# A change to a kernel

A Trainium2 kernel in raw Bass. Each change is traced through the code before it is run; then its result is given, and at the end why.

## The inputs

From the reference program:

~~~python
D_MODEL = 1024
BATCH = 1
SEQ = 512
DEPTH = 1
CONV_WIDTH = D_MODEL
CONV_TAPS = 3
POOL_WIDTH = D_MODEL
POOL_WINDOWS = (2, 4, 8, 16)
N_POOL_GROUPS = len(POOL_WINDOWS)
POOL_GROUP = POOL_WIDTH // N_POOL_GROUPS
N_BRANCHES = 2
IN_COLS = 3 * CONV_WIDTH + POOL_WIDTH + N_BRANCHES * D_MODEL
PEER_HEADS = 8
N_KEYS = 128
N_EXPERTS = N_KEYS * N_KEYS
PEER_TOPK = 16
QUERY_DIM = 256
HALF_QUERY = QUERY_DIM // 2
TOKEN_CHUNK = 128
EPS = 1e-6
kernel_name = "hybrid_shortconv_pool_peer_block"
_drawn_inputs = setup_inputs
def setup_inputs(seed: int = 0) -> dict:
    key = jax.random.key(seed)
    ks = jax.random.split(key, 18)
    f32 = jnp.float32
    L, D = DEPTH, D_MODEL
    nrm = lambda k, shape, sc: (jax.random.normal(k, shape, f32) * sc)
    return {
        "x": jax.random.normal(ks[0], (BATCH, SEQ, D), f32),
        "norm_mix_g": 1.0 + nrm(ks[1], (L, D), 0.02),
        "w_in": nrm(ks[2], (L, D, IN_COLS), D ** -0.5),
        "conv_w": nrm(ks[3], (L, CONV_TAPS, CONV_WIDTH), CONV_TAPS ** -0.5),
        "w_conv_out": nrm(ks[4], (L, CONV_WIDTH, D), CONV_WIDTH ** -0.5),
        "pool_w": nrm(ks[5], (L, N_POOL_GROUPS, POOL_GROUP, POOL_GROUP), POOL_GROUP ** -0.5),
        "pool_scale": 1.0 + nrm(ks[6], (L, POOL_WIDTH), 0.02),
        "w_pool_out": nrm(ks[7], (L, POOL_WIDTH, D), POOL_WIDTH ** -0.5),
        "w_out": nrm(ks[8], (L, D, D), D ** -0.5),
        "norm_ffn_g": 1.0 + nrm(ks[9], (L, D), 0.02),
        "w_query": nrm(ks[10], (L, D, PEER_HEADS * QUERY_DIM), D ** -0.5),
        "sub_keys": nrm(ks[11], (L, PEER_HEADS, 2, N_KEYS, HALF_QUERY), HALF_QUERY ** -0.5),
        "expert_u": nrm(ks[12], (L, N_EXPERTS, D), D ** -0.5),
        "expert_v": nrm(ks[13], (L, N_EXPERTS, D), 0.5),
        "norm_final_g": 1.0 + nrm(ks[14], (D,), 0.02),
    }
def setup_inputs(seed=0):
    import zlib
    import numpy as np
    out = dict(_drawn_inputs(seed))
    spreads = {}
    factors = {}
    for name, (base, spread) in spreads.items():
        noise = np.random.default_rng([zlib.crc32(name.encode()), seed]).standard_normal(out[name].shape)
        drawn = base * np.exp(spread * noise) if base else spread * noise
        out[name] = __import__('jax').numpy.asarray(drawn.astype(out[name].dtype))
    for name, factor in factors.items():
        out[name] = (out[name] * factor).astype(out[name].dtype)
    return out
~~~

## The kernel

This version passes the check below. Parts that the changes do not touch are left out, as marked.

~~~python
from contextlib import ExitStack
import numpy as np
import concourse.bass as bass
import concourse.mybir as mybir
F32, F32R, U32 = mybir.dt.float32, mybir.dt.float32r, mybir.dt.uint32
BF16 = mybir.dt.bfloat16
F16 = mybir.dt.float16
ALU, ACT, AX = mybir.AluOpType, mybir.ActivationFunctionType, mybir.AxisListType
P = 128
T = 512
D = 1024
NB = D // P
TAPS = 3
WINDOWS = (2, 4, 8, 16)
PAD = max(WINDOWS)
HEADS = 8
TOPK = 16
KEYS = 128
HALVES = 2 * HEADS
CHUNKS = T // P
EPS = 1e-6
X_PARTS = 4
RAW_GROUPS = 2
WARM_PRODUCTS = 24
HALF = D // 2
SLOTS = 4
ALIGN = 128
LOWEST = -3.4028234663852886e38
N_IN, N_POOL = 4 * NB, len(WINDOWS)
AT_POOL = N_IN
AT_GATE = AT_POOL + N_POOL
AT_OUT = AT_GATE + 4 * NB
AT_QUERY = AT_OUT + NB
AT_U = AT_QUERY + HALVES
AT_V = AT_U + KEYS
N_TILES = AT_V + KEYS
# ... lines 37 to 43 stand in the diff
SPREAD = P // SHARED
DU = DT - EXTRA
DENSE = slice(GT, T - EXTRA)
U_ROWS = PAIRS + EXTRA
ROW_SLOTS = 4
TOP_A, LOW_B = 4, 4
WIDE = TOP_A * TOPK
CANDS = WIDE + (TOPK - TOP_A) * LOW_B
PAIRS_OF_HEADS = HEADS // 2
ONEHOT_AT = 15
TURN_AT = 13
ROUND = 2
TOKENS_PER_ROUND = 64
ROUNDS = DT // TOKENS_PER_ROUND
PLAIN_AT = ONEHOT_AT + ROUND * ROUNDS
U_STEPS = KEYS // SLOTS
TOKENS_PER_GROUP = 4
GROUPS_PER_ROUND = TOKENS_PER_ROUND // TOKENS_PER_GROUP
MASKED = 16
MASKS = DT // MASKED
MASKS_X = -(-EXTRA // MASKED)
THREE_PARTS = MASKED * MASKS_X
MASKS_PER_ROUND = TOKENS_PER_ROUND // MASKED
BATCH = 2 * MASKED
HIGH, LOW = 8, 16
GATE_PARTS = 2
# ... lines 70 to 78 stand in the diff
def early_tile(k):
    step, b = divmod(k, len(EARLY_TILES))
# ... lines 81 to 96 stand in the diff
ROWS_V = (DOTS_TOPK + sum(DOTS_BEFORE) + ROUNDS * sum(DOTS_ROUND) + (U_STEPS - 1 - PLAIN_AT) * sum(DOTS_PLAIN))
# ... lines 98 to 105 stand in the diff
DOTS_LEFT = U_ROWS - ROWS_V
DOT_TILES = -(-2 * DOTS_LEFT // 3)
GELU_GROUP = (SLOTS + DOT_TILES - 1) // SLOTS
PIECE = 32
N_PIECES = DT // PIECE
BLOCK = 4
E2_BLOCK = BLOCK * SLOTS
G_FIRST = (2 * SLOTS - 1, SLOTS)
USES_GATE = NB
USES_OUT = USES_GATE + NB
USES_QUERY = USES_OUT + NB // SLOTS
USES_U = USES_QUERY + HALVES // SLOTS
USES_V = USES_U + U_STEPS
COL_G_MIX, COL_G_FFN, COL_SCALE, COL_CONV = 0, 8, 16, 24
COL_INV = COL_CONV + TAPS * NB
N_PARAMS = COL_INV + PAD
V_BANK = (6, 4, 0, 2)
FINAL_TILES = 3
def g_spans(block):
    first = SLOTS * (BLOCK * block - KEPT_STEPS)
    if first >= 0:
        return ((first, first + E2_BLOCK),)
    if first + E2_BLOCK <= 0:
        return ((first + KEYS, first + KEYS + E2_BLOCK),)
# ... lines 130 to 135 left out
def u_row(q):
    if EXTRA_FIRST <= q < EXTRA_END:
        return True, q - EXTRA_FIRST
    return False, q if q < EXTRA_FIRST else q - EXTRA
def ds(i, n=1):
    return bass.ds(i, n)
class MemoryMap:
    def __init__(self, nc, at):
        self.nc, self.at = nc, at
    def __call__(self, name, shape, dtype=F32):
        size = (2 if dtype in (BF16, F16) else 4) * int(np.prod(shape[1:]))
        tensor = self.nc.alloc_sbuf_tensor_at(name, shape, dtype, offset=self.at)
        self.at += -(-size // ALIGN) * ALIGN
        return tensor
class Chain:
# ... lines 151 to 155 left out
    def leave(self, passes):
        assert self.count == self.per_pass, (self.count, self.per_pass)
# ... lines 158 to 171 left out
def build(nc, x_t, params_d, w_in_d, pool_d, gate_d, w_out_d, query_d, keys_d, u_d, v_d, u_rows, gain_d, out_d,
          act_dram, g_dram, index_dram, extra_dram, x_rows_dram, early_dram):
    ctx = ExitStack()
    with ctx:
        fixed = MemoryMap(nc, -(-nc.sbuf_base // ALIGN) * ALIGN)
        h_at = fixed.at
        h_t = fixed("h_t", [P, NB, T])
        w_raw = fixed("w_raw", [P, SLOTS, D])
        w_hi = fixed("w_hi", [P, SLOTS, D], F32R)
        w_lo = fixed("w_lo", [P, SLOTS, D], F32R)
# ... lines 182 to 184 left out
        scratch_at = fixed.at
# ... lines 186 to 192 left out
        ones = fixed("ones", [P, P])
# ... lines 194 to 198 left out
        front = MemoryMap(nc, fixed.at)
# ... lines 200 to 205 left out
        in_loop = MemoryMap(nc, front.at)
# ... lines 207 to 215 left out
        gate_loop = MemoryMap(nc, front.at)
# ... lines 217 to 220 left out
        peer = MemoryMap(nc, fixed.at)
# ... lines 222 to 224 left out
        rest = MemoryMap(nc, peer.at)
# ... lines 226 to 234 left out
        xn_full = MemoryMap(nc, rest.at)("xn_full", [P, NB, T])
        rows = rest("rows", [P, ROW_SLOTS, D])
        x_tok = rest("x_tok", [P, D])
        dots = rest("dots", [P, PAIRS])
        after_topk = MemoryMap(nc, rest.at)
        masks_at = rest.at
        out_tok = after_topk("out_tok", [P, D])
# ... lines 242 to 252 left out
        x_last = MemoryMap(nc, fixed.at)("x_last", [P, D])
        small = MemoryMap(nc, masks_at + 2 * (1 + EXTRA_PARTS) * MASKED * KEYS)
        expert_last = small("expert_last", [P, PAIRS], U32)
        expert_extra = small("expert_extra", [P, EXTRA], U32)
        dots_extra = small("dots_extra", [P, EXTRA])
        extra_t = small("extra_t", [P, THREE_PARTS])
        extra_rows = expert_last[:].bitcast(F32)
        gate_x = small("gate_x", [P, EXTRA_PARTS, THREE_PARTS], BF16)
        low_hot = small("low_hot", [P, MASKED, LOW, 2], F16)
        low_hot_x = low_hot[:].bitcast(BF16)
        assert small.at <= nc.sbuf_usable_end and small.at >= max(rest.at, after_topk.at)
        beside_xn = MemoryMap(nc, xn_at)
        x_extra = [beside_xn(f"x_extra{k}", [P, NB, T])[:, :, 0:GT] for k in range(X_BUFFERS)]
        assert beside_xn.at <= scratch_at
        assert max(rest.at, after_topk.at) <= nc.sbuf_usable_end and gate_loop.at <= nc.sbuf_usable_end
        g_build = MemoryMap(nc, fixed.at)
        in_scratch = MemoryMap(nc, scratch_at)
        e1_b = in_scratch("e1_b", [P, DT], F16)
        e2_high = in_scratch("e2_high", [P, DT], F16)
        e2_low = in_scratch("e2_low", [P, DT], F16)
        gate_b = in_scratch("gate_b", [P, GATE_PARTS, DT], F16)
        assert in_scratch.at <= scratch_at + 4 * 2 * T
        e2_shifted = MemoryMap(nc, row_stat_at)("e2_shifted", [P, DT], U32)
        in_row_stat = MemoryMap(nc, row_stat_at)
        high_hot = in_row_stat("high_hot", [P, MASKED, HIGH, 2], F16)
        gated_hot = in_row_stat("gated_hot", [P, EXTRA_PARTS, MASKED, HIGH, 2], F16)
        gated_hot_x = gated_hot[:].bitcast(BF16)
        high_hot_x = high_hot[:].bitcast(BF16)
        assert in_row_stat.at <= row_stat_at + 4 * T
        mask_regions = (g_build.at, masks_at)
        masks = [MemoryMap(nc, at)(f"masks{k}", [P, 1 + GATE_PARTS, MASKED // 2, KEYS, 2], F16)
                 for k, at in enumerate(mask_regions)]
        masks_x = [MemoryMap(nc, at)(f"masks_x{k}", [P, 1 + EXTRA_PARTS, MASKED // 2, KEYS, 2], BF16)
                   for k, at in enumerate(mask_regions)]
        g_build.at += 2 * (1 + EXTRA_PARTS) * MASKED * KEYS
        g_sb = g_build("g_sb", [P, 2, KEYS, PIECE])
# ... lines 289 to 295 stand in the diff
        xn_part = MemoryMap(nc, xn_at)
        g_in = [region(f"g_in{k}", [P, N_PIECES, E2_BLOCK, PIECE])
                for k, region in enumerate((v_part, xn_part))]
        gain = xn_part("gain", [P, D])
        assert xn_part.at <= scratch_at
        a_f = v_part("a_f", [P, 2, DT])
        a_hi = v_part("a_hi", [P, SLOTS, DT], F32R)
        a_lo = v_part("a_lo", [P, SLOTS, DT], F32R)
        assert v_part.at <= peer.at
        def kept_at(k, b):
            if k == 0:
                return act_in[:, b, :]
            if k == 1:
                if b < 2:
                    return (e1, e2)[b][:].rearrange("p c h r -> p (c h r)")[:, 0:DT]
                return (gate_t, gate_rest)[b - 2][:]
            if k < KEPT_STEPS - 1:
                return kept[:, k - 2, b, :]
            return act_out[:, b, :]
        def final_sum(c, half):
            if c == 0:
                return out_tok[:, half * T:(half + 1) * T]
            return bank[V_BANK[c] + half][:]
        squares = MemoryMap(nc, xn_at)("squares", [P, NB, T])
        out_sb = MemoryMap(nc, h_at)("out_sb", [P, CHUNKS, D])
# ... lines 321 to 352 left out
        turned, turned_copied = sem("turned"), sem("turned_copied")
# ... lines 354 to 376 left out
        early_loaded = [sem(f"early_loaded{k}") for k in range(EARLY_BUFFERS)]
        early_high, early_low = sem("early_high"), sem("early_low")
        early_stored = [sem(f"early_stored{k}") for k in range(EARLY_BUFFERS)]
# ... lines 380 to 395 left out
        def _(sp):
# ... lines 397 to 401 left out
            def load_all(source, first, count, start=0):
                with sp.Fori(start // SLOTS, count // SLOTS) as i:
# ... lines 404 to 465 left out
        def _(pool):
            pool.memset(ones[:], 1.0).then_inc(consts, 1)
# ... lines 468 to 482 left out
            def load_early(k):
                pool.dma_start(early_raw[k % EARLY_BUFFERS][:], u_d[early_tile(k), :, :]
                               ).then_inc(early_loaded[k % EARLY_BUFFERS], 16)
            def store_early(k):
                pool.wait_ge(early_low, k + 2)
                pool.dma_start(early_dram[k, :, :], early_raw[k % EARLY_BUFFERS][:]
                               ).then_inc(early_stored[k % EARLY_BUFFERS], 16)
            def store_x(g):
                at = P - EXTRA + g * SHARED
                pool.dma_start(x_rows_dram[g * SHARED:(g + 1) * SHARED, :, :],
                               x_last[at:at + SHARED, :].unsqueeze(1).broadcast_to([SHARED, SPREAD, D])
# ... lines 494 to 499 left out
            for k in range(EARLY_BUFFERS):
                load_early(k)
            for k in range(N_EARLY):
                store_early(k)
                if k + EARLY_BUFFERS < N_EARLY:
                    pool.wait_ge(early_stored[k % EARLY_BUFFERS], 16 * (k // EARLY_BUFFERS + 1))
                    load_early(k + EARLY_BUFFERS)
# ... lines 507 to 511 left out
            for q in range(U_ROWS):
                if q == EXTRA_SHOWN:
                    pool.wait_ge(last_ready_index, 1)
                    pool.dma_start(index_dram, expert_last[P - EXTRA:, :]).then_inc(index_stored, 16)
# ... lines 516 to 525 left out
                if q in X_STORED:
                    store_x(X_STORED.index(q))
                if q in X_LOADED:
                    pool.wait_ge(x_rows_stored, 16 * EXTRA_GROUPS)
                    load_extra(X_LOADED.index(q))
# ... lines 531 to 544 left out
        def _(act):
            def load_root_table(count):
                act.activation(warm[:, count - 1:count], ones[:, 0:1], ACT.Sqrt).then_inc(warmed, 1)
# ... lines 548 to 550 left out
            def split_weight(n, slot, times):
# ... lines 552 to 554 left out
                act.activation(w_hi[:, slot, :], w_raw[:, slot, :], ACT.Copy).then_inc(hi_done, 1)
# ... lines 556 to 563 left out
            for j in range(NB):
                if j % (NB // X_PARTS) == 0:
                    act.wait_ge(x_loaded[j * X_PARTS // NB], 16)
                act.activation(xg_hi[j], h_t[:, j, :], ACT.Copy,
                               scale=params[:, COL_G_MIX + j:COL_G_MIX + j + 1]).then_inc(xg_h, 1)
                if j == 0:
                    act.wait_ge(half_loaded, 16)
                    act.activation(w_hi[:, 0, 0:HALF], w_raw[:, 0, 0:HALF], ACT.Copy).then_inc(half_hi, 1)
                if j == NB // 2 - 1:
                    act.wait_ge(raw_loaded[0], 16)
                    act.activation(w_hi[:, 0, HALF:], w_raw[:, 0, HALF:], ACT.Copy).then_inc(hi_done, 1)
# ... lines 575 to 581 left out
            act.activation(row_stat[:], bank[5][:], ACT.Copy).then_inc(spread_copied, 1)
            def norm_block(j):
                act.wait_ge(xn_f, j + 1)
                act.activation(xn_hi[:, j, :], scratch[:, j % 2, :], ACT.Copy).then_inc(xn_h, 1)
            def pool_hi(i):
                act.wait_ge(pf_ready, i + 1)
                act.activation(mix_hi[:, ds(i), :].rearrange("p o t -> p (o t)"), pool_f[:], ACT.Copy
                               ).then_inc(ph_ready, 1)
            def early_split(i, k):
                act.wait_ge(early_loaded[k], 16 * (i - (RAW_GROUPS - 1)))
                act.wait_ge(early_low, EARLY_BUFFERS * (i - RAW_GROUPS) + (k + 1))
                act.activation(early_hi[:], early_raw[k][:], ACT.Copy).then_inc(early_high, 1)
            def u_high(i):
                act.wait_ge(uf_ready, i + 1)
                act.activation(u_hi[:, ds(i), :].rearrange("p o t -> p (o t)"), u_f[:], ACT.Copy).then_inc(uh_ready, 1)
            for i in range(RAW_GROUPS):
                split_weight(SLOTS * i + 4, 0, i + 2)
                pool_hi(i)
                for j in range(4 * i, 2 + 6 * i):
                    norm_block(j)
                for b in range(1, SLOTS):
                    split_weight(SLOTS * i + 4 + b, b, i + 2)
                u_high(i)
                if i == 0:
                    norm_block(2)
                    norm_block(3)
            with act.Fori(RAW_GROUPS, NB) as i:
                act.wait_ge(job_done, SLOTS * i + 1)
                act.activation(p_pad[:, PAD:], bank[0][:], ACT.Copy).then_inc(p_copied, 1)
                early_split(i, 0)
                split_weight(SLOTS * i + 4, 0, i + 2)
                act.wait_ge(job_done, SLOTS * i + 2)
                act.activation(c_sb[:], bank[1][:], ACT.Copy).then_inc(c_copied, 1)
                split_weight(SLOTS * i + 5, 1, i + 2)
# ... lines 616 to 624 stand in the diff
                    j = 2 * g + jo
                    act.activation(mix_hi[:, j, :], bank[4 + 2 * (g % 2) + jo][:], ACT.Copy,
                                   scale=params[:, COL_SCALE + j:COL_SCALE + j + 1]).then_inc(mh_ready, 1)
                split_weight(AT_GATE + g, g, NB + 2)
            for k in range(EARLY_BUFFERS):
                act.wait_ge(early_stored[k], 16 * EARLY_BLOCKS)
            with act.Fori(0, NB) as i:
                for b, sig in ((0, sig_a), (1, sig_b)):
                    act.wait_ge(job_done, SLOTS * i + (AT_GATE + b + 1))
                    act.activation(sig[:], bank[b][:], ACT.Sigmoid).then_inc(sigmoids, 1)
                    split_weight(SLOTS * i + (AT_GATE + SLOTS + b), b, i + (NB + 3))
                for b in (2, 3):
                    split_weight(SLOTS * i + (AT_GATE + SLOTS + b), b, i + (NB + 3))
                act.wait_ge(gf_ready, i + 1)
                act.activation(merged_hi[:, ds(i), :], scratch[:, 0, :], ACT.Copy).then_inc(gh_ready, 1)
            load_root_table(2)
            with act.Fori(0, NB // SLOTS) as i:
                for b in range(SLOTS):
                    split_weight(SLOTS * i + (AT_OUT + SLOTS + b), b, i + (2 * NB + 3))
                    act.wait_ge(h_ready, SLOTS * i + (b + 1))
                    act.activation(scratch[:, b % 2, :], h_t[:, ds(SLOTS * i + b), :], ACT.Square).then_inc(squared, 1)
                    act.activation(xn_hi[:, ds(SLOTS * i + b), :], h_t[:, ds(SLOTS * i + b), :], ACT.Copy,
                                   scale=params[:, ds(SLOTS * i + (COL_G_FFN + b))]).then_inc(xg_h, 1)
            def copy_scores(i, b):
                act.wait_ge(scored, SLOTS * i + (b + 1))
                act.activation(scores[:, :, ds(SLOTS * i + b), :].rearrange("p c o n -> p c (o n)"),
                               bank[4 + b][:].rearrange("p (c n) -> p c n", c=CHUNKS),
                               ACT.Copy).then_inc(scores_ready, 1)
            def query_tile(i, b):
                act.wait_ge(job_done, SLOTS * i + (AT_QUERY + b + 1))
                act.activation(q_sb[:, b, :], bank[b][:], ACT.Copy).then_inc(q_ready, 1)
# ... lines 656 to 662 left out
            act.activation(row_stat[:], bank[6][:], ACT.Copy).then_inc(spread_copied, 1)
# ... lines 664 to 666 left out
            with act.Fori(1, HALVES // SLOTS - 1) as i:
# ... lines 668 to 672 left out
            for j in range(NB):
# ... lines 674 to 678 left out
                act.activation(xn_hi[:, j, DENSE], xn_full[:, j, DENSE], ACT.Copy).then_inc(xn_h, 1)
            query_tile(HALVES // SLOTS - 1, SLOTS - 1)
            copy_scores(HALVES // SLOTS - 1, SLOTS - 1)
            for k in range(2):
                act.wait_ge(x_turned, k + 1)
                act.activation(x_tok[:, k * T:(k + 1) * T], bank[4 + k][:], ACT.Copy).then_inc(x_tok_ready, 1)
# ... lines 685 to 689 left out
            def gelu_tile(step, b, early=False):
                act.wait_ge(job_done, SLOTS * step + (AT_U + b + 1))
                if early:
                    load_early(step, b)
                stored = not isinstance(step, int) or step < U_STEPS - KEPT_STEPS
                to = act_out[:, b, :]
                if not isinstance(step, int) or 0 < step < U_STEPS - KEPT_STEPS:
                    act.wait_ge(act_stored[b // 2], 16 * step)
                elif step == U_STEPS - 1:
                    act.wait_ge(act_stored[b // 2], 16 * (U_STEPS - KEPT_STEPS))
                elif not stored:
                    to = kept_at(step - (U_STEPS - KEPT_STEPS), b)
                if not stored and step < U_STEPS - 1:
                    act.activation(to[:, DU:], ones[:, 0:EXTRA], ACT.Copy).then_inc(ones_set, 1)
                    act.wait_ge(ones_set, SLOTS * (step - (U_STEPS - KEPT_STEPS)) + b + 2)
                act.activation(to[:, 0:DU], bank[b][:, DENSE], ACT.Gelu).then_inc(act_ready, 1)
                split_weight(SLOTS * step + (AT_U + SLOTS + b), b, step + (AT_U // SLOTS + 2))
                if stored and b % 2 == 1:
                    act.wait_ge(act_ready, SLOTS * step + (b + 1))
                    act.dma_start(act_dram[ds(SLOTS // 2 * step + b // 2), :, :].rearrange(
                                      "o p (b t) -> (o p) b t", b=2),
                                  act_out[:, b - 1:b + 1, 0:DU]).then_inc(act_stored[b // 2], 16)
            def copy_g(s, q, scale):
# ... lines 713 to 715 left out
                act.wait_ge(onehots_used, GROUPS_PER_ROUND * s + (SLOTS + q + 1))
                act.activation(g_sb[:, k, :, t:t + TOKENS_PER_GROUP].rearrange("p e t -> p t e"),
                               bank[4 + q % SLOTS][:].rearrange("p (t e) -> p t e", e=KEYS),
                               ACT.Copy, scale=scale).then_inc(g_copied, 1)
            def store_g(s, k):
                act.wait_ge(g_copied, GROUPS_PER_ROUND * s + (SLOTS + 8 * (k + 1)))
                act.dma_start(g_dram[:, ds(2 * s + k), :, :].rearrange("p o e t -> p (o e) t"),
                              g_sb[:, k, :, :]).then_inc(g_stored[k], 16)
            def g_round(s, last=False, midway=None, after=1):
                for b in range(ROUND * SLOTS):
                    gelu_tile(ROUND * s + (ONEHOT_AT + b // SLOTS), b % SLOTS)
                    for q in (2 * b, 2 * b + 1):
                        copy_g(s, q, 1.0 if last and q >= GROUPS_PER_ROUND - SLOTS * MASKS_X else 1.0 / GATE_SCALE)
                    if b % SLOTS == SLOTS - 1:
                        store_g(s, b // SLOTS)
                    if b == after and midway is not None:
                        midway()
            act.activation(act_out[:, :, DU:], ones[:, 0:EXTRA].unsqueeze(1).broadcast_to([P, SLOTS, EXTRA]), ACT.Copy
                           ).then_inc(ones_set, 1)
            act.wait_ge(ones_set, 1)
            gelu_tile(0, 0)
            for k in range(2):
                act.wait_ge(last_turned, k + 1)
                act.activation(x_last[P // 2:, k * T:(k + 1) * T], bank[6 + k][P // 2:, :], ACT.Copy
# ... lines 740 to 767 stand in the diff
                    gelu_tile(step, b)
            g_round(0)
            with act.Fori(1, ROUNDS - 3) as s:
                g_round(s)
            def store_extra():
                act.wait_ge(rows_used, EXTRA_END)
                act.activation(dots_extra[:], dots_extra[:], ACT.Gelu).then_inc(extra_gelu, 1)
                act.wait_ge(extra_gelu, 1)
# ... lines 776 to 782 stand in the diff
                act.wait_ge(extra_opened, 1)
                act.activation(extra_t[:, THREE_PARTS - EXTRA:], bank[TURN_BANK][:, 0:EXTRA], ACT.Copy).then_inc(extra_ready, 1)
            g_round(ROUNDS - 2, midway=open_extra, after=SLOTS)
            g_round(ROUNDS - 1, last=True)
            for step in range(PLAIN_AT, U_STEPS - 1):
                for b in range(SLOTS):
                    gelu_tile(step, b)
            def split_a(m, b):
                act.wait_ge(af_ready, m + 1)
                act.activation(a_hi[:, b, :], a_f[:, b % 2, :], ACT.Copy).then_inc(ah_ready, 1)
            for b in range(SLOTS):
                gelu_tile(U_STEPS - 1, b)
                split_a(b, b)
            def v_group(g):
                for b in range(SLOTS):
                    split_weight(SLOTS * g + (AT_V + b), b, g + (AT_V // SLOTS + 1))
                    split_a(SLOTS * g + b, b)
            gelu_dots_at = GELU_GROUP
            for g in range(1, gelu_dots_at + 1):
                v_group(g)
            for half in range(2):
                act.wait_ge(h_turned, half + 1)
                act.activation(out_tok[:, half * T:(half + 1) * T], bank[V_BANK[0] + half][:], ACT.Copy
                               ).then_inc(tok_opened, 1)
# ... lines 807 to 809 left out
            act.activation(gain[:], gain[:], ACT.Copy, scale=-0.5 / D).then_inc(gain_scaled, 1)
            with act.Fori(gelu_dots_at + 1, U_STEPS) as g:
# ... lines 812 to 816 left out
            for c in range(CHUNKS):
# ... lines 818 to 824 left out
                act.activation(row_norm[:, 1, c:c + 1], row_norm[:, 0, c:c + 1], ACT.Sqrt, scale=1.0 / D
# ... lines 826 to 828 left out
            act.activation(out_sb[:, CHUNKS - 1, 0:T], out_tok[:, 0:T], ACT.Copy,
# ... lines 830 to 833 left out
        def _(pe):
# ... lines 835 to 857 left out
            def sum_squares(to, source, j):
                for c in range(CHUNKS):
                    last = pe.matmul(bank[to][:, c * NB + j:c * NB + j + 1], source[:, c * P:(c + 1) * P],
                                     ones[:, 0:1], start=True, stop=True)
                last.then_inc(summed, 1)
            def spread_inverse(to, count):
                pe.wait_ge(diag_ready, count)
                pe.matmul(bank[to][:], ones[:], row_stat[:], start=True, stop=True).then_inc(spread, 1)
            pe.wait_ge(consts, 1)
            for _ in range(WARM_PRODUCTS):
                pe.matmul(bank[6][:, 0:P], ones[:], ones[:], start=True, stop=True)
# ... lines 869 to 875 left out
            with pe.Fori(RAW_GROUPS, NB) as i:
# ... lines 877 to 892 left out
            with pe.Fori(0, NB) as i:
# ... lines 894 to 898 left out
            with pe.Fori(0, NB // SLOTS) as i:
# ... lines 900 to 924 left out
            with pe.Fori(1, HALVES // SLOTS - 1) as i:
# ... lines 926 to 932 left out
                query_tile(last_group, b, used=xg_used if b == SLOTS - 1 else None)
                if b >= 1:
                    score(last_group, b - 1)
            pe.wait_ge(xn_f, 2 * NB)
            pe.wait_ge(scores_ready, SLOTS * last_group + 2)
            for k in range(2):
                for j in range(4 * k, 4 * k + 4):
                    last = pe.transpose(bank[4 + k][:, (j - 4 * k) * P:(j - 4 * k + 1) * P], xn_full[:, j, 0:GT],
                                        ident[:])
                last.then_inc(x_turned, 1)
            score(last_group, SLOTS - 1)
            def u_tile(step, b, parts=None, early=False):
                if early:
                    pe.wait_ge(lo_loaded[EARLY_TILES.index(b)], 16 * step)
                tile_product(SLOTS * step + (AT_U + b), b, step + (USES_U + 1), xn_hi, xn_lo, parts, NB, tokens=DENSE)
            u_tile(0, 0, xn_l)
            pe.wait_ge(scores_ready, HALVES)
            for k in range(2):
                for j in range(SLOTS * k, SLOTS * (k + 1)):
                    last = pe.transpose(bank[6 + k][:, (j - SLOTS * k) * P:(j - SLOTS * k + 1) * P],
                                        xn_full[:, j, T - P:], ident[:])
                last.then_inc(last_turned, 1)
            for b in range(1, SLOTS):
                u_tile(0, b)
# ... lines 957 to 965 stand in the diff
            for k, tensor in enumerate((e1, e2, best)):
                for c in range(1, CHUNKS):
                    last = pe.transpose(bank[4 + k][:, (c - 1) * P:c * P],
                                        tensor[:, c, :, :].rearrange("p h r -> p (h r)"), ident[:])
                last.then_inc(turned, 1)
            with pe.Fori(TURN_AT, ONEHOT_AT) as step:
                for b in range(SLOTS):
                    u_tile(step, b)
            pe.sem_inc(onehots_used, SLOTS)
            def onehot_round(s, last_round=False, turning=False):
                for b in range(ROUND * SLOTS):
                    if turning and b == SLOTS + TURN_BANK:
                        pe.wait_ge(extra_loaded, 16)
                        pe.wait_ge(bank_free[TURN_BANK], ROUND * s + (ONEHOT_AT + 1 + USES_U + 1))
                        pe.transpose(bank[TURN_BANK][:, 0:EXTRA], extra_rows[0:EXTRA, :], ident[0:EXTRA, 0:EXTRA]
                                     ).then_inc(extra_opened, 1)
                    u_tile(ROUND * s + (ONEHOT_AT + b // SLOTS), b % SLOTS)
                    for q in (2 * b, 2 * b + 1):
                        if q % 4 == 0:
                            pe.wait_ge(masks_ready, MASKS_PER_ROUND * s + (q // 4 + 1))
                        pe.wait_ge(g_copied, GROUPS_PER_ROUND * s + (q + 1))
                        if last_round and q >= GROUPS_PER_ROUND - SLOTS * MASKS_X:
                            held, parts = masks_x[q // 4 % 2], EXTRA_PARTS
                        else:
# ... lines 990 to 997 left out
            with pe.Fori(0, ROUNDS - 2) as s:
                onehot_round(s)
            onehot_round(ROUNDS - 2, turning=True)
            onehot_round(ROUNDS - 1, last_round=True)
            with pe.Fori(PLAIN_AT, U_STEPS) as step:
                for b in range(SLOTS):
                    u_tile(step, b)
# ... lines 1005 to 1036 left out
            with pe.Fori(1, U_STEPS - 1) as g:
# ... lines 1038 to 1049 left out
        def _(dve):
# ... lines 1051 to 1056 left out
            def inverse_rms(sums, columns):
# ... lines 1058 to 1062 left out
                dve.tensor_scalar(var, total, 1.0 / D, EPS, ALU.mult, ALU.add).then_inc(var_ready, 1)
# ... lines 1064 to 1140 left out
                                  mix_hi[:, ds(i), :].rearrange("p o t -> p (o t)").bitcast(F32), ALU.subtract
                                  ).then_inc(pl_ready, 1)
            def early_rest(i, k):
                dve.wait_ge(early_high, EARLY_BUFFERS * (i - RAW_GROUPS) + (k + 1))
                dve.tensor_tensor(early_raw[k][:].bitcast(F32R), early_raw[k][:], early_hi[:].bitcast(F32), ALU.subtract
                                  ).then_inc(early_low, 1)
            def conv_block(i, raw=False):
                tap = lambda k: params[:, ds(TAPS * i + (COL_CONV + k))]
                dve.wait_ge(c_copied, i + 1)
                dve.sem_inc(bank_free[1], 1)
                dve.wait_ge(job_done, SLOTS * i + 3)
                chain.did(dve.tensor_tensor(z_pad[:, TAPS - 1:], bank[2][:], c_sb[:], ALU.mult))
                split_weight(SLOTS * i + 6, 2)
                chain.wait()
                dve.sem_inc(bank_free[2], 1)
                chain.did(dve.tensor_scalar(conv[:, 0, :], z_pad[:, 0:T], tap(0), None, ALU.mult))
                chain.wait()
                chain.did(dve.scalar_tensor_tensor(conv[:, 1, :], z_pad[:, 1:1 + T], tap(1), conv[:, 0, :],
                                                   ALU.mult, ALU.add))
                chain.wait()
                chain.did(dve.scalar_tensor_tensor(conv[:, 0, :], z_pad[:, 2:2 + T], tap(2), conv[:, 1, :],
                                                   ALU.mult, ALU.add))
                if raw:
                    chain.wait()
# ... lines 1165 to 1170 stand in the diff
            def conv_low(i):
                split_weight(SLOTS * i + 7, 3)
                dve.wait_ge(uh_ready, i + 1)
                dve.sem_inc(bank_free[3], 1)
                dve.tensor_tensor(u_lo[:, ds(i), :].rearrange("p o t -> p (o t)"), u_f[:],
                                  u_hi[:, ds(i), :].rearrange("p o t -> p (o t)").bitcast(F32), ALU.subtract
                                  ).then_inc(ul_ready, 1)
            def in_block(i, window):
                pool_block(i, window)
                split_weight(SLOTS * i + 4, 0)
                pool_low(i)
                split_weight(SLOTS * i + 5, 1)
# ... lines 1183 to 1189 stand in the diff
            def scaled_c(i):
                dve.wait_ge(job_done, SLOTS * i + 2)
                dve.tensor_tensor(c_sb[:], bank[1][:], norm_sq[:], ALU.mult).then_inc(c_copied, 1)
            scaled_p(0)
            chain.did(dve.tensor_tensor(norm_sq[:], row_stat[:], row_stat[:], ALU.mult))
            chain.wait()
            scaled_c(0)
            pool_block(0, WINDOWS[0])
            split_weight(4, 0)
            norm_full(0, COL_G_MIX, 0)
            norm_full(0, COL_G_MIX, 1)
            pool_low(0)
            norm_low(0, 0)
            norm_low(0, 1)
            split_weight(5, 1)
            conv_block(0, raw=True)
            norm_full(0, COL_G_MIX, 2)
            norm_full(0, COL_G_MIX, 3)
            conv_low(0)
            norm_low(0, 2)
            norm_low(0, 3)
            scaled_p(1)
            scaled_c(1)
            pool_block(1, WINDOWS[0])
# ... lines 1214 to 1226 left out
            for g, window in enumerate(WINDOWS[1:]):
                with dve.Fori(2 * g + RAW_GROUPS, 2 * g + 2 + RAW_GROUPS) as i:
# ... lines 1229 to 1240 left out
            with dve.Fori(0, NB) as i:
# ... lines 1242 to 1258 left out
            with dve.Fori(0, NB // SLOTS) as i:
# ... lines 1260 to 1279 left out
            def u_split(step, b):
                dve.wait_ge(act_ready, SLOTS * step + (b + 1))
                dve.sem_inc(bank_free[b], 1)
                if is_early(step + 1, b):
# ... lines 1284 to 1425 left out
            for i in range(PAIRS_OF_HEADS):
                dve.wait_ge(scores_ready, SLOTS * (i + 1))
                splits = turns(*QUERY_SPLITS[i])
# ... lines 1429 to 1432 left out
                if i == 1:
                    decode(0, 0, 0, turns(*QUERY_DECODES[0]))
                    decode(1, 0, 1, turns(*QUERY_DECODES[1]))
            decode(0, 4, 0, turns(*QUERY_DECODES[2]))
# ... lines 1437 to 1444 left out
            decode(1, 4, 1, turns(*QUERY_DECODES[3]))
            dve.wait_ge(x_tok_ready, 2)
            rows_done = next_dots(rows_done, DOTS_FIRST)
            for i in range(PAIRS_OF_HEADS):
                search((2, 3), i, turns(*LAST_SPLITS[i]))
                rows_done = next_dots(rows_done, DOTS_SEARCH[i])
                if i % 2 == 1:
                    for s in range(2):
                        decode(2 + s, 2 * (i - 1), s, turns(*LAST_DECODES[i - 1 + s]))
                        rows_done = next_dots(rows_done, DOTS_DECODE[i - 1 + s])
            assert split_next[0] == HALVES + BEFORE_FIRST
# ... lines 1456 to 1487 left out
            def mask_columns(n, held, gated, low, parts):
# ... lines 1489 to 1491 left out
                for k in range(parts):
                    last = dve.tensor_tensor(
# ... lines 1494 to 1497 left out
            def extra_gates():
                last = slice(DT - THREE_PARTS, DT)
                dve.wait_ge(extra_ready, 1)
                chain.did(dve.scalar_tensor_tensor(gate_t[:, last], gate_t[:, last], 1.0 / GATE_SCALE, extra_t[:],
# ... lines 1502 to 1513 left out
                    return masks[n % 2], gated_hot, low_hot[:], high_hot[:], GATE_PARTS
                return masks_x[n % 2], gated_hot_x, low_hot_x, high_hot_x, EXTRA_PARTS
            def mask_half(n, second):
                held, gated, low, high, parts = masks_of(n)
                if second:
                    mask_columns(n, held, gated, low, parts)
                    return
                if n >= 2:
                    dve.wait_ge(onehots_used, SLOTS * n)
                mask_rows(slice(MASKED * n, MASKED * (n + 1)), held)
                three = n >= MASKS - MASKS_X
                if n % 2 == 0 or n == MASKS - MASKS_X:
                    count = MASKED if (n + 1 == MASKS - MASKS_X or n % 2 == 1) else BATCH
                    if n > 0:
                        dve.wait_ge(masks_ready, n)
                    first = MASKED * n - (DT - THREE_PARTS if three else 0)
                    gates = (gate_x if three else gate_b)[:, :, first:first + count]
                    hot_parts(MASKED * n, count, gates, high, gated, low, parts)
            def dve_round(s):
                for b in range(ROUND * SLOTS):
                    n = MASKS_PER_ROUND * s + b // 2 + 1
                    if n == MASKS - MASKS_X and b % 2 == 0:
                        extra_gates()
                    if n < MASKS:
                        mask_half(n, b % 2 == 1)
# ... lines 1539 to 1545 stand in the diff
                chain.wait()
                chain.did(dve.tensor_single_scalar(e2_int, e2_int, LOW - 1, ALU.bitwise_and))
                chain.did(dve.tensor_copy(e2_high[:], e2_shifted[:]))
                chain.wait()
                chain.did(dve.tensor_copy(e2_low[:], e2_int))
                chain.wait()
            for n, count in enumerate(DOTS_BEFORE, BEFORE_FIRST):
                if n == EXP_AT + 1:
                    normalise()
                if n == SLOTS * TURN_AT + 1:
                    split_gates()
                    mask_half(0, False)
                if n == SLOTS * TURN_AT + 2:
                    mask_half(0, True)
                split_tiles(1)
                u_dots(rows_done + sum(DOTS_BEFORE[:n - BEFORE_FIRST]), count)
            rows_done += sum(DOTS_BEFORE)
            for s in range(ROUNDS):
                dve_round(s)
                rows_done += sum(DOTS_ROUND)
            for step in range(PLAIN_AT, U_STEPS - 1):
                for b in range(SLOTS):
                    u_split(step, b)
                    u_dots(rows_done, DOTS_PLAIN[b])
                    rows_done += DOTS_PLAIN[b]
            assert rows_done == ROWS_V
# ... lines 1572 to 1621 left out
            assert v_done == PAIRS
# ... lines 1623 to 1626 left out
            for c in range(CHUNKS):
# ... lines 1628 to 1632 left out
                dve.tensor_scalar(total, row_sum[:, c, 0:1], row_sum[:, c, 1:2], EPS * D, ALU.add, ALU.add
# ... lines 1634 to 1640 left out
                dve.tensor_scalar(factor, n, -3.0 * D, y, ALU.add, ALU.mult).then_inc(row_factor, 1)
# ... lines 1642 to 1644 left out
def tiles(w):
    return w.reshape(NB, P, -1, P).transpose(2, 1, 0, 3).reshape(-1, P, D)
def per_channel(v):
    return v.reshape(NB, P).T
def kernel(x, norm_mix_g, w_in, conv_w, w_conv_out, pool_w, pool_scale, w_pool_out, w_out, norm_ffn_g,
# ... lines 1650 to 1653 left out
    w = tiles(a["w_in"][0]).reshape(6, NB, P, D)
    by_block = lambda *parts: np.stack(parts, 1).reshape(-1, P, D)
# ... lines 1656 to 1658 left out
    arrays = {
# ... lines 1660 to 1668 left out
        "u": a["expert_u"][0].reshape(KEYS, KEYS, NB, P).transpose(1, 3, 2, 0).reshape(KEYS, P, D),
        "v": a["expert_v"][0].reshape(KEYS, KEYS, D).transpose(1, 0, 2),
        "u_rows": a["expert_u"][0].reshape(KEYS, KEYS, D).transpose(1, 0, 2),
        "gain": np.broadcast_to(a["norm_final_g"], (P, D)),
# ... lines 1673 to 1676 left out
    out = nc.dram_tensor("out", (P, CHUNKS, D), F32, kind="ExternalOutput").ap()
    act_dram = nc.dram_tensor("act_dram", (KEYS // 2, P, 2 * DU), F32, kind="Internal").ap()
    g_dram = nc.dram_tensor("g_dram", (P, N_PIECES, KEYS, PIECE), F32, kind="Internal").ap()
    index_dram = nc.dram_tensor("index_dram", (EXTRA, PAIRS), mybir.dt.uint32, kind="Internal").ap()
    extra_dram = nc.dram_tensor("extra_dram", (EXTRA, PAIRS), F32, kind="Internal").ap()
    x_rows_dram = nc.dram_tensor("x_rows_dram", (EXTRA, SPREAD, D), F32, kind="Internal").ap()
    early_dram = nc.dram_tensor("early_dram", (N_EARLY, P, D), F32, kind="Internal").ap()
    build(nc, *aps, out, act_dram, g_dram, index_dram, extra_dram, x_rows_dram, early_dram)
    got = run_bass_kernel_spmd(nc, [arrays], core_ids=[0]).results[0]["out"]
    return np.ascontiguousarray(got.transpose(1, 0, 2)).reshape(1, T, D)
~~~

## The check

Each version is built for the chip and then run in the instruction-level simulator with its race detector on. The run must end, and the outputs must be finite and agree with the reference within bounds. A version can fail by a data race, a semaphore race, a deadlock, NaN or inf, wrong values, a read of memory that it has not written, or a refusal by the build. The simulator fills memory that was never written with NaN and refuses most reads of bytes that still belong to an earlier tile. The race detector takes semaphore waits and drains, with what follows from them, as order. Queue order serves between TensorE's matmuls and transposes, except in the row-tile case below; on another engine it does not order a compute instruction's write after an earlier compute instruction's read, whatever the distance. It also counts as data races, when nothing orders them, two engines on one PSUM bank and 32-partition quadrant, reads included; two matmuls from different row tiles of one tiling mode into one bank and quadrant; and two Pool instructions in which different Q7 cores both read or both write the same 16 partitions, the cores being counted from each operand's start partition. A wait on an engine's compute instruction covers its earlier compute instructions. Most reads of SBUF or PSUM bytes last written under another tensor's name are refused, padding included.

## Change 1, to the kernel above

~~~diff
--- before.py
+++ after.py
@@ -37,7 +37,7 @@
 GT = P
 DT = T - GT
 PAIRS = HEADS * TOPK
-EXTRA = 40
+EXTRA = 48
 SHARED = 8
 X_BUFFERS = 2
 EXTRA_GROUPS = EXTRA // SHARED
@@ -70,9 +70,10 @@
 EXTRA_PARTS = 3
 GATE_SCALE = 2.0 ** 15
 TURN_BANK = 0
-EARLY_STEPS = 9
+EARLY_STEPS = 12
+EARLY_LOOP = 10
 EARLY_TILES = (1, 3)
-EARLY_BUFFERS = 3
+EARLY_BUFFERS = 4
 EARLY_BLOCKS = NB - RAW_GROUPS
 N_EARLY = EARLY_BUFFERS * EARLY_BLOCKS
 assert N_EARLY == EARLY_STEPS * len(EARLY_TILES)
@@ -81,16 +82,16 @@
     return SLOTS * (step + 1) + EARLY_TILES[b]
 def is_early(step, b):
     return 1 <= step <= EARLY_STEPS and b in EARLY_TILES
-QUERY_SPLITS = ((1, 1, 0, 1, 0, 0, 1), (1, 1, 0, 1, 0, 1, 0), (1, 1, 1, 1, 1, 0, 0), (1, 1, 1, 1, 1, 0, 0))
-QUERY_DECODES = ((0, 1), (0, 1), (1, 1), (1, 1))
-LAST_SPLITS = ((2, 0, 1, 1, 1, 0, 1), (1, 1, 1, 0, 1, 0, 1), (2, 1, 0, 1, 1, 0, 1), (1, 1, 1, 0, 1, 1, 0))
-LAST_DECODES = ((1, 1), (1, 1), (2, 1), (2, 1))
+QUERY_SPLITS = ((1, 1, 0, 1, 0, 0, 1), (1, 1, 0, 1, 0, 1, 0), (1, 1, 1, 1, 1, 0, 0), (2, 0, 1, 1, 1, 0, 0))
+QUERY_DECODES = ((0, 1), (0, 1), (2, 0), (2, 0))
+LAST_SPLITS = ((2, 1, 1, 0, 1, 1, 0), (2, 0, 1, 1, 1, 0, 1), (2, 1, 1, 0, 2, 0, 0), (2, 1, 1, 0, 2, 0, 0))
+LAST_DECODES = ((1, 1), (1, 1), (2, 1), (1, 1))
 DOTS_FIRST = 1
-DOTS_SEARCH = (1, 1, 1, 2)
-DOTS_DECODE = (1, 1, 1, 1)
-BEFORE_FIRST = 44
+DOTS_SEARCH = (1, 2, 2, 2)
+DOTS_DECODE = (1, 2, 2, 2)
+BEFORE_FIRST = 45
 EXP_AT = BEFORE_FIRST + 2
-DOTS_BEFORE = (2, 1, 2, 1, 2, 2, 1, 2, 2, 1, 1, 1, 1, 2, 2, 1)
+DOTS_BEFORE = (1, 2, 2, 1, 2, 2, 1, 2, 2, 1, 1, 1, 1, 2, 1)
 DOTS_ROUND = (1, 1, 1, 2, 1, 1, 1, 2)
 DOTS_PLAIN = (2, 2, 1, 2)
 DOTS_TOPK = DOTS_FIRST + sum(DOTS_SEARCH) + sum(DOTS_DECODE)
@@ -98,8 +99,8 @@
 EXTRA_FIRST = DOTS_TOPK + 7
 EXTRA_END = EXTRA_FIRST + EXTRA
 EXTRA_SHOWN = DOTS_TOPK + ROW_SLOTS - 1
-X_STORED = (4, 5, 6, 7, 8)
-X_LOADED = (10, 11)
+X_STORED = (4, 5, 6, 7, 8, 9)
+X_LOADED = (12, 13)
 assert EXTRA_SHOWN + 2 < EXTRA_FIRST and len(DOTS_BEFORE) == SLOTS * ONEHOT_AT - BEFORE_FIRST
 KEPT_STEPS = 5
 assert U_STEPS - KEPT_STEPS >= PLAIN_AT and KEPT_STEPS == 5
@@ -289,7 +290,7 @@
         assert g_build.at <= rest_at
         early = MemoryMap(nc, in_loop.at)
         early_raw = [early(f"early_raw{k}", [P, D]) for k in range(EARLY_BUFFERS)]
-        early_hi = early("early_hi", [P, D], F32R)
+        early_hi = MemoryMap(nc, scratch_at)("early_hi", [P, D], F32R)
         assert early.at <= nc.sbuf_usable_end
         v_part = MemoryMap(nc, fixed.at)
         act_in = v_part("act_in", [P, SLOTS, DT])
@@ -616,9 +617,10 @@
                 pool_hi(i)
                 early_split(i, 1)
                 split_weight(SLOTS * i + 6, 2, i + 2)
+                early_split(i, 2)
                 split_weight(SLOTS * i + 7, 3, i + 2)
                 u_high(i)
-                early_split(i, 2)
+                early_split(i, 3)
             for g in range(N_POOL):
                 act.wait_ge(job_done, AT_POOL + g + 1)
                 for jo in range(2):
@@ -740,28 +742,23 @@
                                ).then_inc(x_last_ready, 1)
             for b in range(1, SLOTS):
                 gelu_tile(0, b, early=b in EARLY_TILES)
-            with act.Fori(1, EARLY_STEPS) as step:
+            with act.Fori(1, EARLY_LOOP) as step:
                 for b in range(SLOTS):
                     gelu_tile(step, b, early=b in EARLY_TILES)
-            with act.Fori(EARLY_STEPS, BEFORE_FIRST // SLOTS) as step:
-                for b in range(SLOTS):
-                    gelu_tile(step, b)
-            for m in range(BEFORE_FIRST // SLOTS * SLOTS, EXP_AT):
-                gelu_tile(m // SLOTS, m % SLOTS)
+            for m in range(SLOTS * EARLY_LOOP, EXP_AT):
+                gelu_tile(m // SLOTS, m % SLOTS, early=is_early(m // SLOTS + 1, m % SLOTS))
             act.wait_ge(shifted, 1)
             for c in range(CHUNKS):
                 act.activation(best[:, c, :, :], best[:, c, :, :], ACT.Exp, scale=stat[:, 3, c:c + 1]
                                ).then_inc(exp_ready, 1)
             for m in range(EXP_AT, SLOTS * TURN_AT):
-                gelu_tile(m // SLOTS, m % SLOTS)
+                gelu_tile(m // SLOTS, m % SLOTS, early=is_early(m // SLOTS + 1, m % SLOTS))
             for k, turned_to in enumerate((e1_b[:], gate_rest[:].bitcast(U32), gate_t[:])):
                 act.wait_ge(turned, k + 1)
                 act.activation(turned_to, bank[4 + k][:, 0:DT], ACT.Copy, scale=GATE_SCALE if k == 2 else 1.0
                                ).then_inc(turned_copied, 1)
             act.activation(gate_b[:, 0, :], bank[6][:, 0:DT], ACT.Copy, scale=GATE_SCALE).then_inc(turned_copied, 1)
-            act.activation(extra_t[:, 0:THREE_PARTS - EXTRA], ones[:, 0:THREE_PARTS - EXTRA], ACT.Copy
-                           ).then_inc(turned_copied, 1)
-            act.wait_ge(turned_copied, 5)
+            act.wait_ge(turned_copied, 4)
             act.sem_inc(g_copied, SLOTS)
             with act.Fori(TURN_AT, ONEHOT_AT) as step:
                 for b in range(SLOTS):
@@ -776,7 +773,7 @@
                 for h in range(EXTRA_GROUPS):
                     act.dma_start(extra_dram[h * SHARED:(h + 1) * SHARED, :].rearrange("t (q j) -> (t q) j", j=SHARED),
                                   dots_extra[:, h * SHARED:(h + 1) * SHARED]).then_inc(extra_stored, 16)
-            g_round(ROUNDS - 3, midway=store_extra, after=2)
+            g_round(ROUNDS - 3, midway=store_extra, after=SLOTS)
             act.wait_ge(extra_stored, 16 * EXTRA_GROUPS)
             act.dma_start(extra_rows[0:EXTRA, :], extra_dram).then_inc(extra_loaded, 16)
             def open_extra():
@@ -957,9 +954,7 @@
             with pe.Fori(1, EARLY_STEPS + 1) as step:
                 for b in range(SLOTS):
                     u_tile(step, b, early=b in EARLY_TILES)
-            with pe.Fori(EARLY_STEPS + 1, TURN_AT) as step:
-                for b in range(SLOTS):
-                    u_tile(step, b)
+            assert EARLY_STEPS + 1 == TURN_AT
             pe.wait_ge(x_last_ready, 2)
             pe.wait_ge(x_tok_ready, 2)
             pe.wait_ge(gates_ready, 1)
@@ -1165,6 +1160,7 @@
                     chain.did(dve.tensor_tensor(conv[:, 0, :], conv[:, 0, :], row_stat[:], ALU.mult))
                 else:
                     early_rest(i, 1)
+                    early_rest(i, 2)
                 dve.wait_ge(job_done, SLOTS * i + 4)
                 chain.wait()
                 dve.tensor_tensor(u_f[:], bank[3][:], conv[:, 0, :], ALU.mult).then_inc(uf_ready, 1)
@@ -1183,7 +1179,7 @@
                 early_rest(i, 0)
                 conv_block(i)
                 conv_low(i)
-                early_rest(i, 2)
+                early_rest(i, 3)
             def scaled_p(i):
                 dve.wait_ge(job_done, SLOTS * i + 1)
                 dve.tensor_tensor(p_pad[:, PAD:], bank[0][:], row_stat[:], ALU.mult).then_inc(p_copied, 1)
@@ -1539,7 +1535,7 @@
                     split_tiles(1)
                     u_dots(rows_done + sum(DOTS_ROUND[:b]), DOTS_ROUND[b])
             def split_gates():
-                dve.wait_ge(turned_copied, 5)
+                dve.wait_ge(turned_copied, 4)
                 e2_int = gate_rest[:].bitcast(U32)
                 chain.did(dve.tensor_tensor(gate_b[:, 1, :], gate_t[:], gate_b[:, 0, :], ALU.subtract))
                 chain.did(dve.tensor_single_scalar(e2_shifted[:], e2_int, 4, ALU.logical_shift_right))
~~~

### Trace

**1. Hunks, in order.**
- `EXTRA` 40→48. Derived: `EXTRA_GROUPS` 5→6, `DU` 344→336, `DENSE` 128:464, `U_ROWS` 168→176, DRAM shapes.
- `EARLY_STEPS` 9→12, new `EARLY_LOOP` 10, `EARLY_BUFFERS` 3→4.
- Split and dot tables, `BEFORE_FIRST` 44→45.
- `X_STORED` gets six entries; `X_LOADED` becomes (12, 13).
- `early_hi` moves to `scratch_at`.
- ACT in-loop: `early_split(i, 2)` moves ahead of the last weight split, `early_split(i, 3)` is added.
- ACT step loops are rewritten; the `extra_t` fill is removed; `turned_copied` 5→4.
- `store_extra` moves to `after=SLOTS`.
- PE loop from `EARLY_STEPS + 1` to `TURN_AT` is removed.
- DVE: `early_rest(i, 2)` goes inside `conv_block`, `early_rest(i, 3)` at the end; its wait becomes 4.

**2. Build-time counts.** `N_EARLY` = 4·6 = 24 = 12·2. `DOTS_BEFORE` has 15 entries, and 4·15−45 = 15. `DOTS_TOPK` = 1+7+7 = 15, so `EXTRA_FIRST` = 22, `EXTRA_END` = 70, `EXTRA_SHOWN` = 18, and 20 < 22 holds. `PLAIN_AT` = 27 and `DOTS_BEFORE` sums to 22, so `ROWS_V` = 15+22+60+28 = 125.

**3. Split assertion.** `split_next[0] == HALVES + BEFORE_FIRST` becomes 61. Old tables: 18+6+22+10 = 56 against 60, so four splits are made in unprinted lines. New tables: 18+6+24+9 = 57; with four that is 61. The assertion holds.

**4. V phase.** `DOTS_LEFT` = 51, `DOT_TILES` = 34, `GELU_GROUP` = 37//4 = 9 (before: 46, 31, 8). The lines feeding `assert v_done == PAIRS` are left out; the printed ACT side uses the name `gelu_dots_at` throughout.

**5. Space.** The `early` map held 3·4096 + 4096 = 16384 bytes and now holds 4·4096 = 16384. `dots_extra` and `expert_extra` go from 160 to 192 bytes, both padded to 256. `early_hi` is 4096 bytes at `scratch_at`; the assert `in_scratch.at <= scratch_at + 4 * 2 * T` gives scratch the same 4096. No overflow.

**6. Does `early_hi` overwrite live scratch on entry?** Earlier users are `norm_block`, which reads `scratch[:, j % 2, :]` on ACT for j = 0..7 before the loop, and DVE's norm functions. The first `early_split(2, 0)` stands after `act.wait_ge(job_done, SLOTS * i + 1)`, value 9. Job 9 is a product over the normalised blocks, which are finished by those very reads (`xn_h`, and the low parts). A PE completion therefore lies between reads and write, provided the unprinted PE lines wait on both parts, as the product's data demand. ACT's queue order, which would not serve for write after read, is not needed.

**7. Does scratch get rewritten too soon on exit?** The next printed use is the gate loop's `merged_hi` copy from `scratch[:, 0, :]`, filled by DVE before `gf_ready`. DVE's last read is `early_rest(7, 3)`. Pool's last `store_early(23)` waits `early_low` 25, which is the initial one plus 24 rests. ACT waits `early_stored[k]` for 16·6 = 96 on every buffer before the first `sigmoids` increment. A DVE write that uses a sigmoid is behind that chain. The read at the gate names freshly written bytes, so ownership is right too. Whether unprinted loop lines use scratch cannot be seen; the pool-group line printed goes bank to `mix_hi` directly.

**8. Handshake inside the loop.** For i = 2: splits wait `early_low` 1, 2, 3, 4; rests wait `early_high` 1, 2, 3, 4. For i = 5: 13..16. For i = 7: 21..24. Each split waits for the previous rest, so the one `early_hi` buffer is safe.
Deadlock? ACT's `early_split(i, 2)` needs `early_rest(i, 1)`, which stands behind DVE `split_weight(SLOTS * i + 6, 2)`. ACT issued its half of that weight one line earlier. DVE's `early_rest(i, 2)` then needs `early_split(i, 2)`, ahead of `u_high`, so the later `uf_ready` does not close a cycle. `early_split(i, 3)` needs only rest 2; DVE's `conv_low` needs `uh_ready`, already issued by `u_high`. The order advances.

**9. Pool buffers.** Loads 0..3 fill four buffers. `early_loaded[k]` reaches 16·(i−1): 16 at i = 2, 96 at i = 7. Each reload follows its own `early_stored` wait. One load per semaphore is in flight, as the Trainium skill's DMA page on semaphore increments asks.

**10. ACT early loads.** Low tiles are needed for steps 1..12, so calls must come at steps 0..11, b = 1 and 3. Step 0 is direct; `Fori(1, 10)` gives steps 1..9; m = 40..46 gives 41, 43, 45; m = 47 comes from the second loop by `is_early(12, 3)`. From m = 48, `is_early(13, ...)` is false. That is 24 loads. PE's `Fori(1, 13)` waits 16·step up to 192 per semaphore, matching twelve loads, and step 13 starts at `TURN_AT`; the removed loop would be empty and carried only `u_tile`.

**11. Exp placement.** `EXP_AT` = 47. ACT goes through m = 46 before `shifted`. DVE enters its loop after splits through m = 44, giving weights through tile 48, so gelu 46 does not depend on anything past `shifted`. `normalise()` at n = 48 keeps the same distance as before.

**12. Removed `extra_t` fill.** `THREE_PARTS` = 16·3 = 48, so the fill would have width 0. The copy in `open_extra` now writes 0:48 from `bank[TURN_BANK][:, 0:EXTRA]`, and `extra_gates` waits `extra_ready`. `turned_copied` receives 3 + 1 = 4; both printed waits say 4.

**13. Could `store_extra` hang?** It waits `rows_used` 70. DVE begins round 3 with 37+30 = 67 rows; tiles b = 0, 1, 2 bring 70. ACT waits only after its b = 4 work, so everything DVE needs for b = 2 is already issued. At the former `after=2` this would have been tighter. `extra_stored` expects 96 from six DMAs.

**14. Extra rows.** `store_x` starts at partition 80 + 8g, ending at 128; `x_last` is written from 64. Six stores at q = 4..9 precede the wait for 96 at q = 12. Pool blocks on `last_ready_index` at q = 18, while DVE's top-k phase needs rows 0..14 only. PE's transpose takes 48 rows with `ident[0:48, 0:48]`, legal in size. `index_dram` reads rows 80: of `expert_last`, disjoint from rows 0:48 rewritten later.

**15. Weighing.** The riskiest new access is `early_hi` in scratch. Entry is covered by `act.wait_ge(job_done, SLOTS * i + 1)` and exit by `act.wait_ge(early_stored[k], 16 * EARLY_BLOCKS)`. What remains lies in unprinted lines: V-phase counts and other scratch users. No printed line yields a fault, so the forecast is that it passes.

Verdict before the run: it passes the check (chance of passing: 80 in 100).

### Result

The version passed the check. It also gave the right result on a Trainium2 chip.

## Why change 1 passed

A near version deadlocked:

~~~text
DeadlockException: Deadlock detected!
simulate(): machine quiescent with 7 timeline(s) still parked — deadlock:
  Core 0: DVE waits for ACT, ACT waits for DVE.
  The program has branches, so an instruction said to be still to come may never run.
  Core 0: DVE is stuck at I-7830 (TensorTensor, kernel.py:1050): hi_done (Sem113) is 14 and must be >= 15. ACT I-2736 (Activation, kernel.py:556) adds 1 on each pass of its loop, and ACT is stuck in that loop at I-2763; 151 more instructions would add to it.
[cut]
~~~

From that version to this one:

~~~diff
--- before.py
+++ after.py
@@ -617,6 +617,6 @@
                 pool_hi(i)
                 early_split(i, 1)
+                split_weight(SLOTS * i + 6, 2, i + 2)
                 early_split(i, 2)
-                split_weight(SLOTS * i + 6, 2, i + 2)
                 split_weight(SLOTS * i + 7, 3, i + 2)
                 u_high(i)
~~~

The tightest place is the third early split inside the input loop. `early_split(i, 2)` waits `early_low` for `early_rest(i, 1)`. On DVE that rest comes late in `conv_block`, after `split_weight(SLOTS * i + 6, 2)`, which needs ACT's `hi_done` for the same tile.

In this version ACT issues `split_weight(SLOTS * i + 6, 2, i + 2)` first and `early_split(i, 2)` second. DVE therefore gets its high part, reaches `early_rest(i, 1)` and releases ACT. DVE's following `early_rest(i, 2)` is answered by that split before ACT reaches `u_high`.

The near version swapped the two ACT lines. At i = 2 the tile is 14, whose high part is the fifteenth. The message has DVE stuck because `hi_done` "is 14 and must be >= 15". ACT I-2736, an activation that adds to it on each pass, is in the loop where ACT is stuck at I-2763. The message does not print what ACT waits for. It is likely `early_low` 3, for which `early_rest(2, 1)` is missing behind the very split DVE is blocked in.

The rule comes from the code: where two in-order streams wait on each other, each stream must issue an increment before any of its own waits that the other stream can answer only after receiving that increment.

The trace in hindsight. The forecast was right. Step 8 decided it: it named `early_rest(i, 1)` behind DVE's `split_weight(SLOTS * i + 6, 2)` and ACT's matching split one line before `early_split(i, 2)`, the pair the near version swapped.

One statement in step 8 is false: "`early_split(i, 3)` needs only rest 2". It also waits `early_loaded[3]` for 16·(i−1), which step 9 covers.

Steps 3, 4, 6 and 7 leaned on left-out lines: the four unprinted splits, the V-phase counts, PE's waits and other scratch users. The pass settles these for the checker, and the chip gave the right result.

To carry over. When a lockstep handshake between two engines gains another exchange per loop pass, list both engines' waits and increments in program order and check that no new wait stands before an increment that the other engine needs in order to reach the answering instruction.
